# A change to a kernel

A Trainium2 kernel in raw Bass. Each change is traced through the code before it is run; then its result is given, and at the end why.

## The inputs

From the reference program:

~~~python
D_MODEL = 2048
BATCH = 1
SEQ = 256
DEPTH = 2
GRID_W = 64
CTX_LEN = 256
HEAD_DIM = 128
AXIS_DIM = HEAD_DIM // 2
N_Q_HEADS = 8
N_KV_HEADS = 2
ATTN_W = N_Q_HEADS * HEAD_DIM
KV_W = N_KV_HEADS * HEAD_DIM
CONV_W = D_MODEL - ATTN_W
SHORT_K = 3
KV_LO = ATTN_W
KV_HI = ATTN_W + 2 * KV_W
EVEN_IN_W = KV_HI + 3 * CONV_W
HYENA_W = D_MODEL
FILTER_BANDS = 16
FILTER_EMB = 1 + 2 * FILTER_BANDS
FILTER_HIDDEN = 64
FILTER_MOD_SHIFT = 0.05
D_FF = 4 * D_MODEL
ROPE_THETA = 10000.0
Q_BLOCK = 128
EPS = 1e-6
N_EVEN = (DEPTH + 1) // 2
N_ODD = DEPTH // 2
LAST_CTX_READ = ((DEPTH - 1) // 2) * 2
kernel_name = 'hybrid_gqa_shortconv_hyena_dit'
~~~

The reference program's inputs, by name, type and shape:

~~~text
x: float32 [1, 256, 2048]
c: float32 [1, 2048]
ctx: float32 [1, 256, 2048]
c_ctx: float32 [2048]
mod_w: float32 [2, 2048, 12288]
mod_b: float32 [2, 12288]
norm_mix_g: float32 [2, 2048]
norm_ffn_g: float32 [2, 2048]
ffn_w1: float32 [2, 2048, 8192]
ffn_w2: float32 [2, 8192, 2048]
ev_w_in: float32 [1, 2048, 4608]
ev_q_norm: float32 [1, 128]
ev_k_norm: float32 [1, 128]
ev_conv_w: float32 [1, 3, 1024]
ev_w_out: float32 [1, 2048, 2048]
od_w_in: float32 [1, 2048, 6144]
od_conv_w: float32 [1, 3, 6144]
od_conv_b: float32 [1, 6144]
od_f_w1: float32 [1, 33, 64]
od_f_b1: float32 [1, 64]
od_f_freq: float32 [1, 64]
od_f_w2: float32 [1, 64, 64]
od_f_b2: float32 [1, 64]
od_f_w3: float32 [1, 64, 4096]
od_f_decay: float32 [1, 4096]
od_skip: float32 [1, 2048]
od_w_out: float32 [1, 2048, 2048]
final_g: float32 [2048]
~~~

## The kernel

This version passes the check below. Parts that the changes do not touch are left out, as marked.

~~~python
import math
from contextlib import ExitStack
import concourse.bass as bass
import numpy as np
from concourse import mybir
ALU = mybir.AluOpType
ACT = mybir.ActivationFunctionType
AX = mybir.AxisListType
F32 = mybir.dt.float32
F32R = mybir.dt.float32r
ds = bass.ds
P = 128
D_MODEL = 2048
T = 256
NCH = D_MODEL // P
# ... lines 16 to 27 left out
EPS = 1e-6
# ... lines 29 to 33 left out
U_CONV = 3
U_EVOUT = 9
# ... lines 36 to 38 left out
U_F1 = 61
U_END = 93
START = 8
START_COLS = (4, 0, 5, 1, 6, 2, 7, 3)
# ... lines 43 to 53 stand in the diff
MU_F1 = 36
EIGHT = [(0, i) for i in range(8)]
def share(n, units, mods):
    return [(c // 8, c % 8) for c in range(n * mods * 8 // units, (n + 1) * mods * 8 // units)]
# ... lines 58 to 75 left out
class Steps:
    def __init__(self, eng, sem):
        self.eng, self.sem, self.base, self.n = eng, sem, 0, 0
    def done(self, ins):
        ins.then_inc(self.sem, 1)
# ... lines 81 to 105 left out
def kernel_body(nc, x_in, ctx_in, vec_in, tab_in, fwd_in, rope_in, inv_in, small_in, fw3_in, decay_in,
                    mod_first, mod_rest, ffn_w1, ffn_w2, ev_w_in, ev_w_out, od_w_in, od_w_out, out):
    stack = ExitStack()
    with stack:
# ... lines 110 to 113 left out
        with ExitStack() as early:
            early_a = early.enter_context(nc.sbuf_tensor("early_a", [P, NCH, 2 * T], F32))
            early_b = early.enter_context(nc.sbuf_tensor("early_b", [P, NCH, 2 * T], F32))
            decay = early.enter_context(nc.sbuf_tensor("decay", [P, 2, D_MODEL], F32))
# ... lines 118 to 124 left out
        wide = sb("wide", [P, D_MODEL])
# ... lines 126 to 131 left out
        silu = sb("silu", [P, 3, 32])
        gm = sb("gm", [P, NCH])
        gmc = sb("gmc", [P, NCH])
        summed = sb("summed", [P, 4, T + 2])
        worked = sb("worked", [P, 4, T])
        sq_sum = sb("sq_sum", [P, T])
        rstd = sb("rstd", [P, T])
        scr = sb("scr", [P, SCR])
        acc4 = stack.enter_context(nc.psum_tensor("acc", [P, 4, 512], F32))
        aux4 = stack.enter_context(nc.psum_tensor("aux", [P, 4, 512], F32))
        acc, aux = ([four[:, i, :] for i in range(4)] for four in (acc4, aux4))
        BANKS = (acc4, aux4)
        NORM_BANKS = {2: aux, 3: acc, 4: aux, 5: acc}
        k_dram = nc.dram_tensor("k_freq", [4, P, 4, 512], F32, kind="Internal").ap()
# ... lines 146 to 151 stand in the diff
        decay_row = early_a[0:1, 0:8, :]
        fw3 = [t[0:FHID, 8:12, :] for t in (early_a, early_b)]
        fwd_first = early_b[:, 12:14, :]
        sq_early = early_b[:, 14:16, :].rearrange("p k (h t) -> p (k h) t", h=2)
# ... lines 156 to 183 left out
        EARLY, WIDE = m_slots(True), m_slots(False)
        NARROW = [m_raw[:, i % 2, :] for i in range(4)]
# ... lines 186 to 192 left out
        stat = sb("stat", [P, 6, 24])
# ... lines 194 to 200 left out
        def ctx_items(g):
            return [i for k in range(4 * g, 4 * g + 4) for i in
                    ((x, rstd, gm, lambda k: mc[:, 0, k:k + 1], act_a, k),
                     (ctx_raw, sq_sum, gmc, lambda k: mc[:, 1, k:k + 1], act_b, k))]
        consts_in = sem("consts_in")
# ... lines 206 to 209 left out
        decay_landed = sem("decay_landed")
# ... lines 211 to 229 left out
        silu_full = sem("silu_full")
        silu_wide = sem("silu_wide")
        mv_ready = sem("mv_ready")
        mc_ready = sem("mc_ready")
        expc = sem("expc")
        silu_ready = sem("silu_ready")
# ... lines 236 to 241 left out
        sq_steps = sem("sq_steps")
        ms_full = sem("ms_full")
        var_ready = sem("var_ready")
        root_ready = sem("root_ready")
        diag_ready = sem("diag_ready")
        bc_full = sem("bc_full")
# ... lines 248 to 258 left out
        win_ready = sem("win_ready")
# ... lines 260 to 292 left out
        def _(sp):
# ... lines 294 to 308 left out
            def mod_tiles(tiles, slots):
                for mu, i in tiles:
                    if isinstance(mu, int) and mu == 0 and i < 4:
                        if i == 0:
                            sp.wait_ge(filt_made, 8)
                        elif i == 1:
                            for stored in k_stored[0:2]:
                                sp.wait_ge(stored, 64)
                        elif i == 2:
                            sp.wait_ge(kf_full, 16)
                        else:
                            sp.wait_ge(row_turned, START)
                    elif isinstance(mu, int) and mu == MU_F1 and i < 4:
                        sp.wait_ge(m_steps, MU_F1 * 8)
                    elif slots is NARROW:
                        sp.wait_ge(m_steps, mu * 8 + (i - 1))
                    else:
                        sp.wait_ge(m_steps, mu * 8 + (i - 3))
                    sp.dma_start(slots[i % 4], mod_rest[ds(mu * 512 + i // 2 * P, P), i % 2 * 1024:i % 2 * 1024 + 1024])\
                        .then_inc(m_landed[i % 4], 16)
# ... lines 329 to 339 left out
            def mods(mu, tiles=EIGHT):
                return [(mu + m, i) for m, i in tiles]
# ... lines 342 to 350 left out
                if (u, kg) == (0, 3):
                    sp.dma_start(x[:, :, :], x_in).then_inc(x_landed, 16)
                elif (u, kg) == (1, 3):
                    sp.dma_start(ctx_raw, ctx_in).then_inc(ctx_landed, 16)
# ... lines 355 to 368 stand in the diff
            for n in range(1, 10):
                if n < 6:
                    w, col, across = ev_w_in, n // 3 * 512 + (KV_HI + (2 * CONV_W, 0, CONV_W)[n % 3]), 9
                else:
                    w, col, across = ev_w_out, n * 512 - 3072, 4
                unit(U_CONV + n, w, col // 4, across, mix_mods(n), mix_mods(n - 1))
            def mlp_mods(q, u, w_row, w2_row, mu, count, before):
                for n in range(8):
                    w, row, across = (ffn_w1, q * 512 + w_row * 4, 16) if n < 4 else (ffn_w2, q * 2048 + w2_row, 4)
                    unit(u + n, w, row + n % 4 * P, across, mods(mu, share(n, 8, count)),
# ... lines 379 to 407 left out
        def _(pe):
            def gemm(u, rhs, ready=None, mid=None, first=False, opening=False, closing=False, banks=acc):
# ... lines 410 to 414 left out
                def bank(ft):
# ... lines 416 to 462 left out
            def gemm_wide(u, rhs, ready, banks, opening=False):
# ... lines 464 to 468 left out
                for kg in range(4):
# ... lines 470 to 487 left out
                    for ft in range(4):
                        for kc in range(4):
                            k = 4 * kg + kc
                            mm = pe.matmul(banks[:, ft, 0:T], w_lo[:, kg % 2, kc * 512 + ft * P:kc * 512 + ft * P + P],
                                           rhs[:, k, 0:T], start=False, stop=(k == 15))
                        if kg == 3:
# ... lines 494 to 508 stand in the diff
            pe.wait_ge(row_clear, 2)
# ... lines 510 to 529 stand in the diff
                if j:
                    pe.wait_ge(kout_ready, j * 4 - 2 + 2 * tt)
                else:
                    pe.wait_ge(decay_made, 6 + 2 * tt)
                for i in range(2):
                    mm = pe.matmul(aux[2 * tt + i][:, :], fh[:, i, tt * P:tt * P + P], fw3[i][:, j, :],
                                   start=True, stop=True)
                mm.then_inc(h_full, 1)
            def spectrum(j, parts):
                pe.wait_ge(filt_made, j * 2 + 2)
                for r in parts:
                    for tt in range(2):
                        mm = pe.matmul(aux[r][:, :], fwd_first[:, tt, r * P:r * P + P],
                                       (f_sum if r < 2 else f_dif)[:, tt, :], start=(tt == 0), stop=(tt == 1))
                    mm.then_inc(kf_full, 1)
            def mod_rows(u, kg):
                if kg == 0 and u >= 2:
                    pe.wait_ge(row_copied, u - 1)
                slot, n = SEQ[u, kg] % 4, SEQ[u, kg] // 4
                pe.wait_ge(landed[slot], n * 16 + 16)
                for kc in range(4):
                    k = 4 * kg + kc
                    mm = pe.matmul(acc[u % 2][32 * kc:32 * kc + 2, :], silu[:, 0, k:k + 17:16],
                                   w_raw[:, slot, kc * 512:kc * 512 + 512], start=(kg == 0), stop=(kg == 3))
                mm.then_inc(row_full if kg == 3 else raw_used, 1)
            def mod_turn(u):
                pe.wait_ge(row_copied, u + 1)
                if u >= 2:
                    pe.wait_ge(mc_ready, u - 1)
                    pe.wait_ge(rstd_ready, min(u - 1, 2))
                for ft in range(4):
                    mm = pe.matmul(acc[2 + u % 2][:, 2 * ft:2 * ft + 2], rows[:, u % 2, ft * P:ft * P + P], pick,
                                   start=True, stop=True)
                mm.then_inc(row_turned, 1)
            def keys_values(kg, between=()):
# ... lines 565 to 593 left out
                        mm.then_inc(psum_full, 1)
                if kg < 3:
                    mm.then_inc(ws_free, 1)
                for step in steps:
# ... lines 598 to 663 stand in the diff
            for g in range(N_KV):
                for kc in range(4):
                    mm = pe.transpose(acc[g][:, kc * P:kc * P + P], vT[:, g, kc * P:kc * P + P], ident)
                mm.then_inc(vt_full, 1)
            for n in range(6):
                pe.wait_ge(hsq_ready, n + 1)
                for i in range(4):
                    mm = pe.matmul(aux[0][:, 4 * n + i:4 * n + i + 1], hsq[:, n % 2, i * P:i * P + P], ones[:, 0:1],
# ... lines 672 to 684 left out
            for n in range(6):
# ... lines 686 to 688 left out
                pe.matmul(aux[1 + n % 2][:, :], ones, diag[:, n % 2, :], start=True, stop=True).then_inc(hbc_full, 1)
# ... lines 690 to 785 left out
        def _(dve):
            own = Steps(dve, dve_s)
            TT, TS, STT = dve.tensor_tensor, dve.tensor_scalar, dve.scalar_tensor_tensor
            def lo(u, kg, first=False):
                dve.wait_ge(hi_done, u * 4 + (kg + 1))
                if not first:
                    if kg == 1:
                        dve.wait_ge(psum_full, u * 4)
                    else:
                        dve.wait_ge(ws_free, u * 3 + (0, 0, 1, 2)[kg])
                TT(w_lo[:, kg % 2, :], w_raw[:, kg, :], w_hi[:, kg % 2, :].bitcast(F32), ALU.subtract)\
                    .then_inc(lo_done, 1)
            def mod_tiles(tiles, slots):
                for mu, i in tiles:
                    dve.wait_ge(m_landed[i % 4], mu * 32 + 16 * (i // 4 + 1))
                    raw = slots[i % 4]
                    STT(out=raw, in0=raw, scalar=1.0, in1=wide[:, i % 2 * 1024:i % 2 * 1024 + 1024], op0=ALU.mult,
                        op1=ALU.mult, accum_out=m_part[:, i:i + 1]).then_inc(m_steps, 1)
                    if i == 7:
                        dve.wait_ge(m_steps, mu * 8 + 8)
                        TT(m_part[:, 8:12], m_part[:, 0:8:2], m_part[:, 1:8:2], ALU.add).then_inc(m_pair, 1)
                        dve.wait_ge(m_pair, mu + 1)
                        TT(mv[:, ds(mu * 4 + 32, 4)], m_part[:, 8:12],
                           vec[:, ds(mu * 4 + (VEC["mod_b"][0] + 32), 4)], ALU.add).then_inc(mv_ready, 1)
            def body(u, fetched, post=None, mod=None, tiles=EIGHT, mid=None, last=False, slots=WIDE, closing=False):
                tiles = [] if mod is None else [(mod + m, i) for m, i in tiles]
                part = [tiles[len(tiles) * i // 4:len(tiles) * (i + 1) // 4] for i in range(4)]
                mod_tiles(part[0], slots)
                lo(u, 2)
                if mid:
                    mid()
                mod_tiles(part[1], slots)
                lo(u, 3)
                mod_tiles(part[2], slots)
                if not last:
                    lo(u + 1, 0)
                mod_tiles(part[3], slots)
                fetched()
                if not last and not closing:
                    lo(u + 1, 1)
                if post:
                    post()
            def fetch(u, ft, dst):
                dve.wait_ge(psum_full, u * 4 + (ft + 1))
                dve.tensor_copy(dst, acc[ft][:, 0:T]).then_inc(psum_free, 1)
# ... lines 831 to 841 left out
            def all_sums(u, banks, low):
                dve.wait_ge(low_copied, low)
                TT(summed[:, :, 1:T + 1], banks[:, :, 0:T], summed[:, :, 1:T + 1], ALU.add).then_inc(psum_free, 4)
            def hidden(u, m, b):
                dve.wait_ge(psum_free, u * 4 + 4)
                for h in range(0, 4, 2):
                    c = summed[:, h:h + 2, 1:T + 1]
                    STT(out=worked[:, h:h + 2, :], in0=c, scalar=0.0, in1=c, op0=ALU.max, op1=ALU.mult).then_inc(b_val, 2)
                for h in range(0, 4, 2):
# ... lines 851 to 864 stand in the diff
                for ft in range(4):
                    dve.wait_ge(psum_full, u * 4 + (ft + 1))
                    xc = x[:, ds(m * 4 + ft, 1), :].rearrange("p o t -> p (o t)")
                    STT(out=xc, in0=acc[ft][:, 0:T], scalar=mv[:, ds(m * 4 + (gate + ft), 1)], in1=xc,
                        op0=ALU.mult, op1=ALU.add).then_inc(psum_free, 1)
            def wide_residual(u, m, gate, xu, step, gates=None):
                if gates is not None:
                    dve.wait_ge(mv_ready, gates)
                for ft in range(4):
                    dve.wait_ge(psum_free, u * 4 + (ft + 1))
                    xc = x[:, m * 4 + ft, :]
                    STT(out=xc, in0=center(ft), scalar=mv[:, m * 4 + gate + ft:m * 4 + gate + ft + 1], in1=xc,
                        op0=ALU.mult, op1=ALU.add).then_inc(x_done, 1)
# ... lines 878 to 880 left out
            def closing_residual(u, m, gate, xu, step, banks=acc):
                def add(i):
                    dve.wait_ge(sq_act, xu * 4 + (33 + i))
                    dve.wait_ge(sq_steps, step + i)
                    TT(sq_sum[:, :], sq_sum[:, :], worked[:, i, :], ALU.add).then_inc(sq_steps, 1)
                for ft in range(4):
                    dve.wait_ge(psum_full, u * 4 + (ft + 1))
                    xc = x[:, m * 4 + ft, :]
                    STT(out=xc, in0=banks[ft][:, 0:T], scalar=mv[:, m * 4 + gate + ft:m * 4 + gate + ft + 1], in1=xc,
                        op0=ALU.mult, op1=ALU.add).then_inc(psum_free, 1)
                    if ft:
                        add(ft - 1)
                add(3)
# ... lines 894 to 900 stand in the diff
                own.wait(own.done(TT(s[4], s[3], s[0], ALU.mult)))
                own.wait(own.done(TS(s[5], s[4], -0.5, 1.5, ALU.mult, ALU.add)))
                own.wait(own.done(TT(s[3], s[2], s[5], ALU.mult)))
            def norm(n, sums=None):
                root(2, NORM_BANKS[n][0][:, 0:2] if sums is None else sums, n + 1, ms_full, var_ready, root_ready, D_MODEL)
                for tt in range(2):
                    ins = TS(sq_sum[:, tt * P:tt * P + P], ident, stat[:, 3, tt:tt + 1], None, ALU.mult)
                ins.then_inc(diag_ready, 1)
            def modulate(base, items, n_rstd, between=None):
                dve.wait_ge(rstd_ready, n_rstd)
                for i in range(len(items) + 2):
                    if i < len(items):
                        src, r, g, _, dst, k = items[i]
                        if i >= 4:
                            dve.wait_ge(normed, base + i - 3)
                        STT(out=center(i % 4), in0=src[:, k, :], scalar=g[:, k:k + 1], in1=r[:, :],
                            op0=ALU.mult, op1=ALU.mult).then_inc(xn_ready, 1)
                    if i >= 2:
                        _, _, _, shift, dst, k = items[i - 2]
                        dve.wait_ge(nrm_hi, base + i - 1)
                        STT(out=dst[:, k, T:2 * T], in0=center((i - 2) % 4), scalar=shift(k),
                            in1=dst[:, k, 0:T].bitcast(F32), op0=ALU.add, op1=ALU.subtract).then_inc(normed, 1)
                    if i == 9 and between:
                        between()
            def gain(dst, scale, g):
                own.wait(own.done(STT(out=dst[:, :], in0=scale, scalar=1.0, in1=g, op0=ALU.add, op1=ALU.mult)))
            for tt in range(2):
                dve.memset(acc[tt][:, :], 0.0).then_inc(row_clear, 1)
# ... lines 929 to 931 left out
            own.wait(own.done(TS(silu[:, 2, :], silu[:, 1, :], 1.0, None, ALU.add)))
            own.wait(own.done(dve.reciprocal(silu[:, 1, :], silu[:, 2, :])))
            TT(silu[:, 0, :], vec[:, 0:32], silu[:, 1, :], ALU.mult).then_inc(silu_ready, 1)
            dve.wait_ge(silu_ready, 1)
            for layer in range(2):
                dve.wait_ge(z_full, layer + 1)
                z, k1, k2 = mlp_t[:, 0, :], mlp_t[:, 1, :], mlp_t[:, 3, :]
                own.wait(own.done(TS(z, acc[2 + layer][0:FHID, 0:T], vec[0:FHID, V("f_b%d" % (layer + 1))],
                                     vec[0:FHID, V("f_freq")], ALU.add, ALU.mult)))
                own.wait(own.done(TS(k1, z, 1 / TWO_PI, ROUND, ALU.mult, ALU.add)))
                own.wait(own.done(TS(k2, k1, ROUND, None, ALU.subtract)))
                for part in TWO_PI_PARTS:
                    own.wait(own.done(STT(out=z, in0=k2, scalar=-part, in1=z, op0=ALU.mult, op1=ALU.add)))
                TS(k1, z, -PI_IN, PI_IN, ALU.max, ALU.min).then_inc(arg_ready, 1)
            def first_modulation(u):
                c = START_COLS[u] * 4
                dve.wait_ge(row_turned, u + 1)
                TT(mc[:, :, c:c + 4], acc[2 + u % 2][:, 0:8].rearrange("p (f s) -> p s f", s=2),
                   v_("mod_b", c, 4).unsqueeze(1).to_broadcast([P, 2, 4]), ALU.add).then_inc(mc_ready, 1)
            def first_gains(g):
                dve.wait_ge(mc_ready, 2 * g + 2)
# ... lines 953 to 955 left out
                own.wait(own.done(STT(out=gmc[:, c], in0=mc[:, 1, 16 + 4 * g:20 + 4 * g], scalar=1.0,
                                      in1=v_("mix_g", 4 * g, 4), op0=ALU.add, op1=ALU.mult)))
            def windowed(j, tt):
                dve.wait_ge(win_ready, j * 2 + (tt + 1))
                dve.wait_ge(h_full, j * 2 + (tt + 1))
                if j or tt:
                    dve.wait_ge(filt_made, j * 2 + tt)
                for i in range(2):
                    mark = own.done(STT(out=filt[:, i, :], in0=win[:, tt, i, :], scalar=0.05, in1=aux[2 * tt + i][:, :],
                                        op0=ALU.add, op1=ALU.mult))
# ... lines 966 to 997 stand in the diff
            first_modulation(6)
            lo(0, 2)
            first_modulation(7)
            first_gains(3)
            modulate(24, ctx_items(3), 2)
            lo(0, 3)
            dve.wait_ge(normed, 32)
            for stored in k_stored:
                dve.wait_ge(stored, 64)
            dve.wait_ge(silu_wide, 4)
            lo(1, 0)
            for ft in range(4):
                dve.wait_ge(psum_full, ft + 1)
                dve.tensor_copy((kT if ft < 2 else vT)[:, ft % 2, :], aux[ft][:, :]).then_inc(psum_free, 1)
            lo(1, 1)
# ... lines 1013 to 1020 left out
            def diagonals(n):
                if n >= 2:
                    dve.wait_ge(hbc_full, n - 1)
                for i in range(4):
                    ins = TS(diag[:, n % 2, i * P:i * P + P], ident, stat[:, 3, 4 * n + i:4 * n + i + 1], None, ALU.mult)
                ins.then_inc(hdiag_ready, 1)
            def two(ap):
                return ap.rearrange("p (i t) -> p i t", i=2)
            def rotate(n):
                m = ROT_INDEX[n]
                dve.wait_ge(rot_full, m + 1)
                tmp = two(worked[:, :, :].rearrange("p f t -> p (f t)")[:, m % 2 * 512:m % 2 * 512 + 512])
# ... lines 1033 to 1038 stand in the diff
                    diagonals(n + 1)
                dve.wait_ge(hbc_full, n + 1)
                STT(out=pair(n), in0=pair(n), scalar=v_("k_norm" if n < 2 else "q_norm"), in1=two(aux[1 + n % 2][:, :]),
# ... lines 1042 to 1047 stand in the diff
                dve.wait_ge(s_full, i + 1)
                own.wait(own.done(dve.tensor_reduce(hstat[:, p:p + 1], aux[p][:, :], AX.X, ALU.max)))
                TS(hstat[:, 2 + p:3 + p], hstat[:, p:p + 1], -SCALE, None, ALU.mult).then_inc(negmax_ready, 1)
            def normalize(i):
# ... lines 1052 to 1054 left out
                TS(prob[:, p, :], prob[:, p, :], hstat[:, 6 + p:7 + p], None, ALU.mult).then_inc(p_ready, 1)
            def head_low(h):
                dve.wait_ge(b_hi, h + 1)
                TT(act_b[:, h, T:2 * T], acc[2 + h % 2][:, 0:T], act_b[:, h, 0:T].bitcast(F32), ALU.subtract)\
                    .then_inc(b_made, 1)
            for i in range(2 * N_Q):
# ... lines 1061 to 1068 stand in the diff
            head_low(N_Q - 2)
            head_low(N_Q - 1)
            def conv(dst, src_ft, weights, bias):
                for ft in range(4):
                    s = summed[:, ft, :]
                    w = [vec[:, ds(weights(k) + ft, 1)] for k in range(3)]
                    if bias is None:
                        own.done(TS(dst(ft), s[:, 1:T + 1], w[1], None, ALU.mult))
                    else:
                        own.done(TS(dst(ft), s[:, 1:T + 1], w[1], vec[:, ds(bias + ft, 1)], ALU.mult, ALU.add))
# ... lines 1079 to 1084 left out
            def gate_c(j):
                dve.wait_ge(low_copied, j * 12 + 4)
                TT(c_blk[:, :, :], BANKS[j][:, :, 0:T], summed[:, :, 1:T + 1], ALU.add).then_inc(psum_free, 4)
            def conv_u(j):
                u = j * 3 + (U_CONV + 1)
                dve.wait_ge(psum_free, u * 4 + 4)
                for ft in range(4):
                    mark = own.done(TT(center(ft), center(ft), c_blk[:, ft, :], ALU.mult))
                own.wait(mark)
                conv(lambda ft: y_blk[:, ft, :], None, lambda k: j * 4 + (VEC["ev_conv"][0] + 8 * k), None)
            def gate_b(j):
                u = j * 3 + (U_CONV + 2)
                own.wait(own.last())
                dve.wait_ge(psum_free, u * 4 + 4)
                for ft in range(4):
# ... lines 1100 to 1106 stand in the diff
            clear_squares(34)
# ... lines 1108 to 1115 stand in the diff
                modulate(base, x_items(shift), n + 1, lambda: lo(u, 1))
            def mlp_mods(q, u, layer, f0, mu, count, first_gate, xu, step, closing=False):
                low0 = 124 * layer + LOW_F0
                for n in range(8):
                    if n == 4:
                        clear_squares(step)
                    v, tiles = u + n, share(n, 8, count)
                    gate = 80 + 96 * layer
                    if n == 7 and closing:
# ... lines 1125 to 1220 left out
        def _(act):
            own = Steps(act, act_s)
            def f(out_, in_, func, **kw):
                return act.activation(out_, in_, func, **kw)
            def hi(u, kg, first=False):
                if isinstance(u, int) and u == 0:
                    act.wait_ge(landed[kg], SEQ[None, kg] // 4 * 16 + 16)
                else:
                    act.wait_ge(landed[kg], u * 16 + (16 * START + 16))
                if not first:
                    act.wait_ge(hi_used, u * 4 + (kg - 1))
                    act.wait_ge(lo_done, u * 4 + (kg - 1))
                f(w_hi[:, kg % 2, :], w_raw[:, kg, :], ACT.Copy).then_inc(hi_done, 1)
            def low_halves(u, banks):
                act.wait_ge(psum_full, u * 4 + 4)
                f(summed[:, :, 1:T + 1], banks[:, :, T:2 * T], ACT.Copy).then_inc(low_copied, 4)
            def body(u, evac=None, mid=None, late_mid=None, last=False, closing=False, banks=None):
                hi(u, 2)
                if mid:
                    mid()
                hi(u, 3)
                if late_mid:
                    late_mid()
                if not last:
                    hi(u + 1, 0)
                    if banks is not None:
                        low_halves(u, banks)
                    if not closing:
                        hi(u + 1, 1)
                if evac:
                    evac()
                if closing and not last:
                    hi(u + 1, 1)
            def high(dst, val):
                for ft in range(4):
                    act.wait_ge(b_val, val + (ft + 1))
                    f(act_b[:, dst(ft), 0:T], worked[:, ft, :], ACT.Copy).then_inc(b_hi, 1)
# ... lines 1258 to 1262 left out
            def wide_squares(m, done):
                for ft in range(4):
                    act.wait_ge(x_done, done + (ft + 1))
                    f(worked[:, ft, :], x[:, m * 4 + ft, :], ACT.Square).then_inc(sq_act, 1)
            def hidden_high(m, val):
                for h in range(0, 4, 2):
                    act.wait_ge(b_val, val + (h + 2))
                    f(act_b[:, m * 4 + h:m * 4 + h + 2, 0:T], worked[:, h:h + 2, :], ACT.Copy).then_inc(b_hi, 2)
# ... lines 1271 to 1276 stand in the diff
            def norm(n, dst):
                norm_root(n)
                norm_spread(n, dst, NORM_BANKS[n][1][:, 0:T])
            def modulate(base, items):
                for i, (_, _, _, shift, dst, k) in enumerate(items):
                    act.wait_ge(xn_ready, base + i + 1)
                    f(dst[:, k, 0:T], summed[:, i % 4, 1:T + 1], ACT.Identity, bias=shift(k)).then_inc(nrm_hi, 1)
            act.wait_ge(consts_in, 32)
# ... lines 1285 to 1293 stand in the diff
                    f(decay[:, i, j * 512:j * 512 + 512], aux[j][:, :], ACT.Abs).then_inc(decay_made, 1)
            take_decay(0)
            act.wait_ge(arg_ready, 2)
            f(fh[:, 0, :], mlp_t[:, 1, :], ACT.Sin).then_inc(sin_done, 1)
            act.wait_ge(sin_done, 2)
            f(fh[:, 1, 1:T], fh[:, 0, 0:T - 1], ACT.Copy).then_inc(sin_done, 1)
            def row_copy(u):
# ... lines 1301 to 1303 left out
                f(rows[:, u % 2, :], acc[u % 2][:, :], ACT.Copy).then_inc(row_copied, 1)
            def windows(j):
                act.wait_ge(decay_made, 8)
                for tt in range(2):
                    if j:
                        act.wait_ge(filt_made, j * 2 + (tt - 1))
                    for i in range(2):
                        ins = f(win[:, tt, i, :], decay[:, i, j * 512:j * 512 + 512], ACT.Exp,
                                scale=v_("minus_t", 2 * tt + i, 1))
                    ins.then_inc(win_ready, 1)
            def spectrum_out(j, parts=range(4)):
                for r in parts:
                    act.wait_ge(kf_full, j * 4 + (r + 1))
                    if j:
                        act.wait_ge(k_stored[r], j * 16)
                    f(kout[r], aux[r][:, :], ACT.Copy).then_inc(kout_ready, 1)
                    act.wait_ge(kout_ready, j * 4 + (r + 1))
                    act.dma_start(k_dram[j:j + 1, :, r, :].rearrange("o p c -> (o p) c"), kout[r])\
                        .then_inc(k_stored[r], 16)
            def squares_in(n, ks):
                src = (x, ctx_raw)[n]
                act.wait_ge((x_landed, ctx_landed)[n], 16)
                for k in ks:
                    if k >= 4 or n:
                        act.wait_ge(sq_steps, 17 * n + k - 2 if k >= 4 else 17)
                    f(sq_early[:, k % 4, :], src[:, k, :], ACT.Square).then_inc(sq_act, 1)
            take_decay(1)
            windows(0)
# ... lines 1332 to 1369 stand in the diff
                body(m + U_Q)
            act.wait_ge(psum_free, 4 * U_CONV)
            for g in range(N_KV):
                act.wait_ge(vt_full, g + 1)
                f(vtok[:, g, :, :].rearrange("p k d -> p (k d)"), acc[g][:, :], ACT.Copy).then_inc(vt_ready, 1)
# ... lines 1375 to 1379 left out
            f(stat[:, 1, :], stat[:, 0, :], ACT.Sqrt).then_inc(hroot_ready, 1)
# ... lines 1381 to 1394 left out
            def head_high(h):
                act.wait_ge(o_full, h + 1)
                f(act_b[:, h, 0:T], acc[2 + h % 2][:, 0:T], ACT.Copy).then_inc(b_hi, 1)
# ... lines 1398 to 1462 left out
def constants():
# ... lines 1464 to 1484 left out
    for a, pos in enumerate((row, col)):
        an = (pos[None, :] * freq[:, None]).astype(f4)
        for half in range(2):
            lo = a * axis + half * q
# ... lines 1489 to 1496 left out
def kernel(**inputs):
# ... lines 1498 to 1519 left out
    for tt in range(2):
# ... lines 1521 to 1540 left out
    args = [nc.dram_tensor(n, a.shape, mybir.dt.from_np(a.dtype), kind="ExternalInput").ap()
            for n, a in arrays.items()]
    args.append(nc.dram_tensor("out", (P, NCH, T), F32, kind="ExternalOutput").ap())
# ... lines 1544 to 1547 left out
~~~

## The check

Each version is built for the chip and then run in the instruction-level simulator with its race detector on. The run must end, and the outputs must be finite and agree with the reference within bounds. A version can fail by a data race, a semaphore race, a deadlock, NaN or inf, wrong values, a read of memory that it has not written, or a refusal by the build. The simulator fills memory that was never written with NaN and refuses most reads of bytes that still belong to an earlier tile. The race detector takes semaphore waits and drains, with what follows from them, as order. Queue order serves between TensorE's matmuls and transposes, except in the row-tile case below; on another engine it does not order a compute instruction's write after an earlier compute instruction's read, whatever the distance. It also counts as data races, when nothing orders them, two engines on one PSUM bank and 32-partition quadrant, reads included; two matmuls from different row tiles of one tiling mode into one bank and quadrant; and two Pool instructions in which different Q7 cores both read or both write the same 16 partitions, the cores being counted from each operand's start partition. A wait on an engine's compute instruction covers its earlier compute instructions. Most reads of SBUF or PSUM bytes last written under another tensor's name are refused, padding included.

## Change 1, to the kernel above

~~~diff
--- before.py
+++ after.py
@@ -43,11 +43,11 @@
 PIECES = []
 for _u in range(START):
     PIECES += [(_u, _kg) for _kg in range(4)]
-    if _u in (3, 5, 6, 7):
-        PIECES.append((None, {3: 0, 5: 1, 6: 2, 7: 3}[_u]))
+    if 3 <= _u <= 6:
+        PIECES.append((None, _u - 3))
 SEQ = {p: i for i, p in enumerate(PIECES)}
 MU_ATTN = 2
-MU_MIX = 3
+MU_MIX = 4
 MU_F0 = 12
 LOW_F0 = 24
 MU_D = 32
@@ -146,6 +146,7 @@
         def v_(name, a=0, n=None):
             o, m = VEC[name]
             return vec[:, o + a:o + a + (m if n is None else n)]
+        ctx_sum = summed[:, 3, 1:T + 1]
         ident = tab[:, 0:128]
         ones = tab[:, 128:256]
         pick = tab[:, 256:258]
@@ -355,14 +356,14 @@
             unit(U_Q, ev_w_in, 0, 9, mods(0), first=True, slots=EARLY)
             unit(U_Q + 1, ev_w_in, P, 9, mods(1), mods(0), slots=EARLY)
             def mix_mods(n):
-                return mods(MU_MIX, share(n, 10, 9)) if n >= 0 else ()
+                return mods(MU_MIX, share(n, 10, 8)) if n >= 0 else ()
             for kg in range(4):
                 sp.wait_ge(lo_done, (U_CONV - 1) * 4 + (kg + 1))
                 row = (KV_HI + 2 * CONV_W) // 4 + kg * 9 * P
                 sp.dma_start(w_raw[:, kg, :], ev_w_in[row:row + P, :]).then_inc(landed[kg], 16)
                 if kg < 2:
                     mod_tiles(mods(1)[2 * kg + 4:2 * kg + 6], EARLY)
-            mod_tiles(mods(MU_ATTN), NARROW)
+            mod_tiles(mods(MU_ATTN) + mods(MU_ATTN + 1), NARROW)
             sp.wait_ge(o_full, N_Q)
             sp.wait_ge(m_steps, MU_MIX * 8)
             mod_tiles(mix_mods(0)[0:4], WIDE)
@@ -494,15 +495,15 @@
                             mm.then_inc(psum_full, 1)
                     if kg < 3:
                         mm.then_inc(ws_free, 1)
-            def norm_sums(n, bank, a):
+            def norm_sums(n, bank, a, src=sq_sum[:, :]):
                 pe.wait_ge(sq_steps, NORM_STEPS[n])
                 for tt in range(2):
-                    mm = pe.matmul(bank[:, a + tt:a + tt + 1], sq_sum[:, tt * P:tt * P + P], ones[:, 0:1],
+                    mm = pe.matmul(bank[:, a + tt:a + tt + 1], src[:, tt * P:tt * P + P], ones[:, 0:1],
                                    start=True, stop=True)
                 mm.then_inc(ms_full, 1)
-            def norm_spread(n, out_):
+            def norm_spread(n, out_, src=sq_sum[:, :]):
                 pe.wait_ge(diag_ready, n + 1)
-                pe.matmul(out_, ones, sq_sum[:, :], start=True, stop=True).then_inc(bc_full, 1)
+                pe.matmul(out_, ones, src, start=True, stop=True).then_inc(bc_full, 1)
             def norm(n):
                 norm_sums(n, NORM_BANKS[n][0], 0)
                 norm_spread(n, NORM_BANKS[n][1][:, 0:T])
@@ -510,20 +511,23 @@
             pe.wait_ge(small_landed, 16)
             pe.matmul(acc[2][0:FHID, 0:T], feats[:, T:T + FHID], feats[:, 0:T], start=True, stop=True)\
                 .then_inc(z_full, 1)
-            pe.wait_ge(silu_ready, 1)
-            pe.wait_ge(consts_in, 32)
-            for i in range(4):
-                for kc in range(4):
-                    k = 4 * i + kc
-                    mm = pe.matmul(aux[i][:, kc * P:kc * P + P], silu[:, 0, k:k + 1].to_broadcast([P, P]), ident,
-                                   start=True, stop=True)
-                mm.then_inc(silu_full, 1)
+            def spread_silu():
+                for i in range(4):
+                    pe.wait_ge(mc_ready, START - 1 if i < 3 else START)
+                    for kc in range(4):
+                        k = 4 * i + kc
+                        mm = pe.matmul(acc[i][:, kc * P:kc * P + P], silu[:, 0, k:k + 1].to_broadcast([P, P]), ident,
+                                       start=True, stop=True)
+                    mm.then_inc(silu_full, 1)
             def spread_decay(i):
                 for j in range(4):
                     if i:
                         pe.wait_ge(decay_made, j + 1)
                     pe.matmul(aux[j][:, :], ones[0:1, :], decay_row[:, 4 * i + j, :], start=True, stop=True)\
                         .then_inc(decay_full, 1)
+            pe.wait_ge(consts_in, 32)
+            pe.wait_ge(decay_landed, 16)
+            spread_decay(0)
             pe.wait_ge(sin_done, 1)
             pe.matmul(acc[3][0:FHID, 0:T], fw2, mlp_t[:, 2, :], start=True, stop=True).then_inc(z_full, 1)
             def filters(j, tt):
@@ -598,66 +602,65 @@
                     step()
             def rows_of(u, kg):
                 return lambda: mod_rows(u, kg)
-            pe.wait_ge(decay_landed, 16)
-            pe.wait_ge(silu_wide, 4)
-            spread_decay(0)
+            spread_decay(1)
+            pe.wait_ge(silu_ready, 1)
             mod_rows(0, 0)
-            spread_decay(1)
             mod_rows(0, 1)
-            mod_rows(0, 2)
             pe.wait_ge(sin_done, 3)
             pe.wait_ge(w3_landed, 32)
             filters(0, 0)
             filters(0, 1)
+            mod_rows(0, 2)
             mod_rows(0, 3)
             pe.wait_ge(fwd_landed, 16)
+            spectrum(0, (0, 1))
+            mod_turn(0)
+            spectrum(0, (2, 3))
             mod_rows(1, 0)
-            spectrum(0, (0, 1))
-            spectrum(0, (2, 3))
-            mod_turn(0)
             mod_rows(1, 1)
-            mod_rows(1, 2)
             filters(1, 0)
             filters(1, 1)
+            mod_rows(1, 2)
             mod_rows(1, 3)
-            pe.wait_ge(mc_ready, 1)
-            norm_sums(0, acc[2], 16)
+            spectrum(1, (0, 1))
             mod_rows(2, 0)
-            spectrum(1, (0, 1))
+            mod_turn(1)
+            spectrum(1, (2, 3))
             mod_rows(2, 1)
-            spectrum(1, (2, 3))
-            norm_spread(0, acc[2][:, T:2 * T])
-            mod_turn(1)
-            mod_rows(2, 2)
             filters(2, 0)
             filters(2, 1)
+            mod_rows(2, 2)
+            pe.wait_ge(mc_ready, 1)
+            norm_sums(0, acc[2], 16, sq_sum[:, :])
+            norm_sums(1, acc[2], 18, ctx_sum)
             mod_rows(2, 3)
+            spectrum(2, (0, 1))
+            mod_rows(3, 0)
+            norm_spread(0, acc[2][:, T:2 * T], sq_sum[:, :])
             pe.wait_ge(mc_ready, 2)
-            norm_sums(1, acc[3], 16)
-            mod_rows(3, 0)
+            norm_spread(1, acc[3][:, T:2 * T], ctx_sum)
+            spectrum(2, (2, 3))
             mod_rows(3, 1)
-            spectrum(2, (0, 1))
-            mod_rows(3, 2)
-            spectrum(2, (2, 3))
-            norm_spread(1, acc[3][:, T:2 * T])
-            mod_turn(2)
-            mod_rows(3, 3)
             filters(3, 0)
             filters(3, 1)
+            mod_turn(2)
+            mod_rows(3, 2)
+            mod_rows(3, 3)
             mod_rows(4, 0)
+            spectrum(3, (0, 1))
             mod_turn(3)
             mod_rows(4, 1)
-            spectrum(3, (0, 1))
+            spectrum(3, (2, 3))
             mod_rows(4, 2)
-            spectrum(3, (2, 3))
             mod_rows(4, 3)
             pe.wait_ge(kout_ready, 16)
-            keys_values(0, [rows_of(5, 0), rows_of(5, 1), rows_of(5, 2), lambda: mod_turn(4), rows_of(5, 3)])
+            keys_values(0, [rows_of(5, 0), lambda: mod_turn(4), rows_of(5, 1), rows_of(5, 2), rows_of(5, 3)])
             keys_values(1, [lambda: mod_turn(5), rows_of(6, 0), rows_of(6, 1), rows_of(6, 2), rows_of(6, 3)])
             keys_values(2, [lambda: mod_turn(6), rows_of(7, 0), rows_of(7, 1), rows_of(7, 2), rows_of(7, 3),
                             lambda: mod_turn(7)])
+            spread_silu()
             keys_values(3)
-            pe.wait_ge(mc_ready, START)
+            pe.wait_ge(silu_wide, 4)
             gemm(U_Q, act_a, first=True)
             gemm(U_Q + 1, act_a)
             pe.wait_ge(psum_free, 4 * U_CONV)
@@ -851,14 +854,14 @@
                     dve.wait_ge(b_hi, b + (h + 2))
                     TT(act_b[:, ds(m * 4 + h, 2), T:2 * T], worked[:, h:h + 2, :],
                        act_b[:, ds(m * 4 + h, 2), 0:T].bitcast(F32), ALU.subtract).then_inc(b_made, 2)
-            def clear_squares(n17):
+            def clear_squares(n17, dst=sq_sum[:, :]):
                 dve.wait_ge(sq_steps, n17) if not (isinstance(n17, int) and n17 == 0) else None
-                dve.memset(sq_sum[:, :], 0.0).then_inc(sq_steps, 1)
-            def add_squares(step, sq, slots, src=worked):
+                dve.memset(dst, 0.0).then_inc(sq_steps, 1)
+            def add_squares(step, sq, slots, src=worked, dst=sq_sum[:, :]):
                 for i, slot in enumerate(slots):
                     dve.wait_ge(sq_act, sq + (i + 1))
                     dve.wait_ge(sq_steps, step + i)
-                    TT(sq_sum[:, :], sq_sum[:, :], src[:, slot, :], ALU.add).then_inc(sq_steps, 1)
+                    TT(dst, dst, src[:, slot, :], ALU.add).then_inc(sq_steps, 1)
             def residual(u, m, gate, gates=None):
                 if gates is not None:
                     dve.wait_ge(mv_ready, gates)
@@ -894,7 +897,7 @@
             def root(width, src, n, full, var, rootr, div):
                 dve.wait_ge(full, n)
                 s = [stat[:, i, 0:width] for i in range(6)]
-                TS(s[0], src, 1.0 / div, EPS, ALU.mult, ALU.add).then_inc(var, 1)
+                TS(s[0], src, 1.0 / div, EPS, ALU.mult, ALU.add).then_inc(var, 2 if width == 4 else 1)
                 dve.wait_ge(rootr, n if var is var_ready else 1)
                 own.wait(own.done(dve.reciprocal(s[2], s[1])))
                 own.wait(own.done(TT(s[3], s[2], s[2], ALU.mult)))
@@ -966,32 +969,36 @@
                 own.wait(mark)
                 own.done(TT(f_sum[:, tt, :], filt[:, 0, :], filt[:, 1, :], ALU.add))
                 TT(f_dif[:, tt, :], filt[:, 0, :], filt[:, 1, :], ALU.subtract).then_inc(filt_made, 1)
-            def squares_in(n):
-                clear_squares(17 * n)
-                add_squares(17 * n + 1, 16 * n, [k % 4 for k in range(NCH)], sq_early)
+            def squares_in(n, dst):
+                clear_squares(17 * n, dst)
+                add_squares(17 * n + 1, 16 * n, [k % 4 for k in range(NCH)], sq_early, dst)
+            def input_norms():
+                root(4, acc[2][:, 16:20], 2, ms_full, var_ready, root_ready, D_MODEL)
+                for n, dst in enumerate((sq_sum[:, :], ctx_sum)):
+                    for tt in range(2):
+                        ins = TS(dst[:, tt * P:tt * P + P], ident, stat[:, 3, 2 * n + tt:2 * n + tt + 1], None, ALU.mult)
+                    ins.then_inc(diag_ready, 1)
             def both(j):
                 windowed(j, 0)
                 windowed(j, 1)
             both(0)
-            squares_in(0)
+            squares_in(0, sq_sum[:, :])
             first_modulation(0)
             both(1)
-            norm(0, acc[2][:, 16:18])
-            dve.wait_ge(bc_full, 1)
-            squares_in(1)
+            squares_in(1, ctx_sum)
             first_modulation(1)
+            both(2)
+            input_norms()
             first_gains(0)
-            both(2)
-            norm(1, acc[3][:, 16:18])
+            modulate(0, ctx_items(0), 2)
             first_modulation(2)
             both(3)
-            modulate(0, ctx_items(0), 2)
             lo(0, 0, True)
             first_modulation(3)
             first_gains(1)
+            lo(0, 1, True)
             modulate(8, ctx_items(1), 2)
             first_modulation(4)
-            lo(0, 1, True)
             first_modulation(5)
             first_gains(2)
             modulate(16, ctx_items(2), 2)
@@ -1033,6 +1040,8 @@
                 own.done(TT(tmp, two(acc[2 + m % 2][:, :]), sin2, ALU.mult))
                 own.wait(own.done(TT(pair(n), pair(n), cos2, ALU.mult)))
                 TT(pair(n), pair(n), tmp, ALU.add).then_inc(head_ready, 1)
+            def attention_tile(i):
+                mod_tiles([(MU_ATTN + i // 8, i % 8)], NARROW)
             diagonals(0)
             for n in range(6):
                 if n + 1 < 6:
@@ -1042,6 +1051,8 @@
                     op0=ALU.mult, op1=ALU.mult).then_inc(hn_ready, 1)
                 if n >= 1 and n - 1 != 1:
                     rotate(n - 1)
+                if n >= 1:
+                    attention_tile(n - 1)
             rotate(5)
             def largest(i):
                 p = i % 2
@@ -1061,8 +1072,8 @@
                 largest(i)
                 if i:
                     normalize(i - 1)
-                if i % 2:
-                    mod_tiles([(MU_ATTN, i // 2)], NARROW)
+                if i >= 5:
+                    attention_tile(i)
                 if i % 2 and i >= 5:
                     head_low((i - 5) // 2)
             normalize(2 * N_Q - 1)
@@ -1100,7 +1111,7 @@
                     TT(worked[:, ft, :], center(ft), y_blk[:, ft, :], ALU.mult).then_inc(b_val, 1)
                 low(lambda ft: ds(j * 4 + (8 + ft), 1), j * 4 + 8)
             for j in range(2):
-                u, t = j * 3 + U_CONV, [share(j * 3 + n, 10, 9) for n in range(3)]
+                u, t = j * 3 + U_CONV, [share(j * 3 + n, 10, 8) for n in range(3)]
                 body(u, lambda: gate_c(j), None, MU_MIX, t[0])
                 body(u + 1, lambda: all_sums(u + 1, BANKS[(j + 1) % 2], j * 12 + 8), lambda: conv_u(j), MU_MIX, t[1])
                 body(u + 2, lambda: all_sums(u + 2, BANKS[j], j * 12 + 12), lambda: gate_b(j), MU_MIX, t[2])
@@ -1108,8 +1119,8 @@
             dve.wait_ge(mv_ready, 4)
             for m in range(3):
                 body(m + U_EVOUT, lambda: residual(m + U_EVOUT, m, 32), lambda: x_squares(m, m * 4 + 35),
-                     MU_MIX, share(m + 6, 10, 9))
-            body(U_EVOUT + 3, lambda: closing_residual(U_EVOUT + 3, 3, 32, 3, 47), None, MU_MIX, share(9, 10, 9), closing=True)
+                     MU_MIX, share(m + 6, 10, 8))
+            body(U_EVOUT + 3, lambda: closing_residual(U_EVOUT + 3, 3, 32, 3, 47), None, MU_MIX, share(9, 10, 8), closing=True)
             def next_input(n, base, layer, shift, g, u):
                 gain(gm, mv[:, shift + 16:shift + 32], v_(g, 16 * layer, 16))
                 norm(n)
@@ -1271,6 +1282,9 @@
             def norm_root(n):
                 act.wait_ge(var_ready, n + 1)
                 f(stat[:, 1, 0:2], stat[:, 0, 0:2], ACT.Sqrt).then_inc(root_ready, 1)
+            def input_roots():
+                act.wait_ge(var_ready, 2)
+                f(stat[:, 1, 0:4], stat[:, 0, 0:4], ACT.Sqrt).then_inc(root_ready, 2)
             def norm_spread(n, dst, src):
                 act.wait_ge(bc_full, n + 1)
                 f(dst[:, :], src, ACT.Copy).then_inc(rstd_ready, 1)
@@ -1285,9 +1299,6 @@
             f(silu[:, 1, :], vec[:, 0:32], ACT.Exp, scale=-1.0).then_inc(expc, 1)
             act.wait_ge(arg_ready, 1)
             f(mlp_t[:, 2, :], mlp_t[:, 1, :], ACT.Sin).then_inc(sin_done, 1)
-            for i in range(4):
-                act.wait_ge(silu_full, i + 1)
-                f(wide[:, i * 512:i * 512 + 512], aux[i][:, :], ACT.Copy).then_inc(silu_wide, 1)
             def take_decay(i):
                 for j in range(4):
                     act.wait_ge(decay_full, 4 * i + j + 1)
@@ -1332,38 +1343,44 @@
             row_copy(0)
             squares_in(0, range(4))
             windows(1)
-            squares_in(0, range(4, 10))
             spectrum_out(0, (0, 1))
-            squares_in(0, range(10, 16))
+            squares_in(0, range(4, 8))
             spectrum_out(0, (2, 3))
+            squares_in(0, range(8, 16))
             row_copy(1)
+            squares_in(1, range(4))
             windows(2)
-            norm_root(0)
-            norm_spread(0, rstd, acc[2][:, T:2 * T])
-            squares_in(1, range(10))
             spectrum_out(1, (0, 1))
-            squares_in(1, range(10, 16))
+            squares_in(1, range(4, 8))
             spectrum_out(1, (2, 3))
+            squares_in(1, range(8, 16))
             row_copy(2)
             windows(3)
-            norm_root(1)
+            input_roots()
+            act.wait_ge(win_ready, 8)
+            hi(0, 0, True)
+            spectrum_out(2, (0, 1))
+            norm_spread(0, rstd, acc[2][:, T:2 * T])
             norm_spread(1, sq_sum, acc[3][:, T:2 * T])
-            spectrum_out(2)
+            spectrum_out(2, (2, 3))
             row_copy(3)
-            hi(0, 0, True)
             modulate(0, ctx_items(0))
-            spectrum_out(3)
+            hi(0, 1, True)
+            spectrum_out(3, (0, 1))
+            spectrum_out(3, (2, 3))
             act.dma_start(rope[:, 0:2 * T + P], rope_in).then_inc(rope_landed, 16)
             row_copy(4)
             modulate(8, ctx_items(1))
             row_copy(5)
-            hi(0, 1, True)
             modulate(16, ctx_items(2))
             row_copy(6)
             hi(0, 2)
             row_copy(7)
+            hi(0, 3)
             modulate(24, ctx_items(3))
-            hi(0, 3)
+            for i in range(4):
+                act.wait_ge(silu_full, i + 1)
+                f(wide[:, i * 512:i * 512 + 512], acc[i][:, :], ACT.Copy).then_inc(silu_wide, 1)
             hi(1, 0)
             hi(1, 1)
             with act.Fori(0, 2) as m:
~~~

### Trace

1. Hunks in order.
- `PIECES`: the `(None, kg)` pieces move from after u = 3, 5, 6, 7 to after u = 3, 4, 5, 6. This changes `SEQ`, the `w_raw` slots and the `landed` values. `MU_MIX` goes from 3 to 4.
- `ctx_sum` is a new view of `summed[:, 3, 1:T+1]`.
- SP: `share(n, 10, 8)`, and `NARROW` now covers two mods.
- PE: `norm_sums`/`norm_spread` take a source; `spread_silu` moves to `acc` near the end; `spread_decay(0)` moves earlier; the opening is reordered.
- DVE: `clear_squares`, `add_squares` and `squares_in` take a destination; `root` increments `var` by 2 at width 4; `input_norms`, `attention_tile`, a reordered opening.
- ACT: `input_roots`; the `wide` copies move to the end; a reordered opening.

2. New sequence numbers. u0 is 0-3, u1 4-7, u2 8-11, u3 12-15, (None,0) = 16, u4 17-20, (None,1) = 21, u5 22-25, (None,2) = 26, u6 27-30, (None,3) = 31, u7 32-35. The None slots mod 4 are 0, 1, 2, 3, so `hi(0, kg)` reading `w_raw[:, kg, :]` still finds its piece. Each slot gets 9 pieces (144), and `hi(1, kg)` waits for 160, the tenth. The totals agree with `START = 8`.

3. Merged norms: is the count handshake right? Two `norm_sums` bring `ms_full` to 2. `root(4, ..., 2, ...)` waits for 2 and raises `var_ready` by 2. `input_roots` waits for 2 and raises `root_ready` by 2. `root` then waits for `root_ready` 2. `diag_ready` gets 1 and 2, one per destination. The later `norm(n)` values n+1 remain consistent.

4. `ctx_sum` storage: does anything disturb it? `clear_squares(17, ctx_sum)` writes it first. `modulate(0, ...)` next writes `center(3)` after `rstd_ready` 2. That follows `bc_full` 2, hence PE's last read of `ctx_sum`. ACT's write of `sq_sum` follows `bc_full` 2, which also covers PE's spread from `sq_sum`.

5. Banks `acc[2]`, `acc[3]`. `norm_sums` writes `acc[2]` after `mc_ready` 1, when DVE has read `mod_turn(0)`. `norm_spread(0)` follows `diag_ready` 1, after DVE read columns 16-19. `norm_spread(1)` follows `mc_ready` 2. `mod_turn(2)` waits for `rstd_ready` 1 and `mod_turn(3)` for 2, so ACT's reads of those two banks are over. No conflict is left there.

6. Filter banks. `spread_decay(1)` waits per bank for `decay_made` j+1. `filters(0, tt)` waits for 6 and 8. `filters(1..3)` wait for `kout_ready`, and each `spectrum(j)` waits for `filt_made` 2j+2. `f_sum` is rewritten by `windowed(j)` after `h_full` 2j+1, and PE issued `filters(j, 0)` after all of `spectrum(j-1)`; a wait on an engine's compute instruction covers its earlier compute instructions. Ordered.

7. Squares: ACT's `17*n + k - 2` matches DVE's steps (clear = 17n+1, add k reaches 17n+k+2). For n = 1, k < 4 it waits for 17, all of n = 0. DVE in `squares_in(1)` needs ACT past `spectrum_out(1, (2, 3))`; PE issues that spectrum before `norm_sums`. No cycle.

8. Slot reuse for piece 16: (4,3) = 20 reuses slot 0. Its weights may land only after `hi(0, 0)` and `lo(0, 0)` read (None,0). ACT has `hi(0, 0, True)` before `row_copy(3)`; DVE has `lo(0, 0, True)` after `both(3)`, and neither needs (4,3). Fine.

9. Piece 21: (5,3) = 25 reuses slot 1. ACT has `hi(0, 1, True)` before `spectrum_out(3, ...)`, and DVE has `lo(0, 1, True)` before `modulate(8, ...)`. Both are ahead of anything needing row 5. Fine; these two calls were moved up with the new order.

10. Piece 26: (6,3) = 30, and 30 % 4 = 2, the slot of (None,2). Have `hi(0, 2)` and `lo(0, 2)` moved up as well? ACT runs `modulate(16, ctx_items(2))`, `row_copy(6)`, `hi(0, 2)`, `row_copy(7)`, `hi(0, 3)`. DVE runs `first_modulation(6)`, `lo(0, 2)`, `first_modulation(7)`. Neither was moved ahead of row 6.

11. Follow it. `row_copy(6)` copies the finished `acc[0]` row, which needs `mod_rows(6, 3)`, the instruction that increments `row_full`. That one does `pe.wait_ge(landed[slot], n * 16 + 16)` with slot 2, n = 7: 128, the eighth load of slot 2. The seventh (112) is (None,2), the value `hi(0, 2)` waits for. A load of (6,3) held until (None,2) is consumed waits for `hi(0, 2)`, behind `row_copy(6)` in ACT's FIFO queue, which waits for `mod_rows(6, 3)`, which waits for that load. DVE closes a second loop: `lo(0, 2)` stands behind `first_modulation(6)`, waiting for `row_turned` 7, from `mod_turn(6)`, which waits for `row_copied` 7.

12. Did the old order have this? Old: (None,2) = 30, followed in slot 2 by 34 = (7,3). `hi(0, 2)` stood before `row_copy(7)` and `lo(0, 2)` before `first_modulation(7)`, so that closed. The old (None,3) = 35 was the last piece. The new (None,3) = 31 is followed in slot 3 by 35 = (7,3), while `hi(0, 3)` stands after `row_copy(7)`: the same loop again.

13. What is unseen: SP's issue loop for `PIECES` and the wait lines of `row_copy` are left out. The printed reads need SP to hold a slot until its piece is read. The old pieces 20, 29 and 34 already reused None slots, so a passing loop needed such a hold. Without one, the load of (6,3) would overwrite `w_raw[:, 2, :]` under `hi(0, 2)`, a data race instead. No printed line orders both safely.

14. Remaining places. `spread_silu` writes `acc[0..2]` after `mc_ready` 7 and `acc[3]` after 8. `mc_ready` 7 follows `row_copy(6)`, but `acc[1]`'s `row_copy(7)` read is covered too: PE passed `mod_turn(7)`, which waits for `row_copied` 8. The `wide` copies precede `silu_wide` 4, which PE waits for before the `gemm`. The mix counts 8 with `MU_MIX` 4 fill mods 4-11, up to `MU_F0` 12. Attention tiles run i = 0..4 in the norm loop and 5..15 after, 16 in all, matching SP's two mods.

15. Weighing: the norm merge and bank reuse hold up. The slot cycle at (6,3) is structural on every schedule: ACT, PE, SP and DVE wait for one another before `keys_values(2)`. The forecast is a deadlock, with a data race on `w_raw` as the lesser alternative should the unseen loop not hold the slot.

Verdict before the run: it deadlocks (chance of passing: 6 in 100).

### Result

The version deadlocked.

~~~text
DeadlockException: Deadlock detected!
simulate(): machine quiescent with 22 timeline(s) still parked — deadlock:
  Core 0: PE waits for SP, SP waits for DVE, DVE waits for PE.
  The program has branches, so an instruction said to be still to come may never run.
  Core 0: PE is stuck at I-2373 (Matmult, kernel.py:556): landed2 (Sem113) is 112 and must be >= 128. SP I-118 (DMACopy, kernel.py:351) would add 16, but SP is stuck at it; 47 more instructions would add to it.
  Core 0: SP is stuck at I-118 (DMACopy, kernel.py:351): lo_done (Sem120) is 2 and must be >= 3. DVE I-16717 (TensorTensor, kernel.py:799) would add 1, but comes 2 instructions after I-16714, where DVE is stuck; 241 more instructions would add to it.
  Core 0: DVE is stuck at I-16714 (TensorTensor, kernel.py:952): row_turned (Sem141) is 6 and must be >= 7. PE I-2401 (Matmult, kernel.py:565) would add 1, but comes 25 instructions after I-2373, where PE is stuck; 1 more instruction would add to it.
  Core 0: PL is stuck at I-23556 (EventSemaphore): 
~~~

## Trying a fix

Steps 10 to 12 found it: PE's `landed2` 112 of 128 is (6,3), SP's `lo_done` 2 of 3 is `lo(0, 2)`, and DVE's `row_turned` 6 of 7 is `first_modulation(6)`. Both engines must split (None,2) before row 6, and (None,3) before row 7.

~~~diff
--- before.py
+++ after.py
@@ -1003,10 +1003,10 @@
             first_gains(2)
             modulate(16, ctx_items(2), 2)
+            lo(0, 2)
             first_modulation(6)
-            lo(0, 2)
+            lo(0, 3)
             first_modulation(7)
             first_gains(3)
             modulate(24, ctx_items(3), 2)
-            lo(0, 3)
             dve.wait_ge(normed, 32)
             for stored in k_stored:
@@ -1374,8 +1374,8 @@
             row_copy(5)
             modulate(16, ctx_items(2))
+            hi(0, 2)
             row_copy(6)
-            hi(0, 2)
+            hi(0, 3)
             row_copy(7)
-            hi(0, 3)
             modulate(24, ctx_items(3))
             for i in range(4):
~~~

`lo(0, 2)` now needs only `hi(0, 2)` and the first `ws_free`, from `keys_values(0)`; `lo(0, 3)` needs the second, from `keys_values(1)`. Neither needs the row whose load it releases, so both loops open. All counts stay as they were. The risk lies in the left-out order inside `keys_values` and in later code that the stop hid, such as the late `silu_wide` and the sixteen attention tiles; the printed waits there appear consistent. Chance of passing: 83 in 100.

The patched version passed the check.

The passing run confirms that the cycle is gone and that nothing behind it fails; no chip run was made. The patch cures the fault and keeps the whole change. `first_modulation(6)` and `row_copy(6)` now stand behind the splits of (None,2), and row 7's behind those of (None,3). Neither hunk was run alone. The cause's "must" presumes the new `PIECES` order; the forecast marked the inside of `keys_values` as left out.

## Why change 1 failed

A refill of a ring slot waits for the last consumer of the piece in it, so that consumer must not stand behind work that needs the refill. The message gives the hold, the code the order. Before the change (None,2) was piece 30, refilled by (7,3), and `lo(0, 2)` preceded `first_modulation(7)`. A chip would hang too: these are unsatisfiable semaphore waits, which the Trainium skill's page on debugging hangs lists as a cause.

The trace in hindsight. Steps 10 and 11 decided it. Step 4 is false in "`modulate(0, ...)` next writes `center(3)`": after `clear_squares`, the `add_squares` sums and the diagonals of `input_norms` write `ctx_sum` first, the latter after `ms_full` 2. The verdict stands without it. Steps 11 and 13 inferred SP's hold, whose lines are left out; the message confirms it as a wait on `lo_done`, which settles step 13's data-race alternative. The cycle that the message names runs through PE, SP and DVE; the ACT half of step 11 rests on the code, and there the wait lines of `row_copy` are left out. Step 12's second cycle, in slot 3, was not reached by the failing run; the patched version does not have it, since `hi(0, 3)` and `lo(0, 3)` now precede row 7's copy and modulation.

To carry over. When the order of loads through a ring of slots, or of their consumers, changes, recompute which piece reuses each slot, and check that every engine issues the old piece's consumer ahead of its first wait that depends on the new piece.
